# Transformer stack with attention, recurrent, state-space and gated feed-forward layers

A Trainium2 kernel in Tile, and a series of changes to it. Each change is traced through the code, then its result is given.

The kernel runs 256 tokens through attention, feed-forward, recurrent and state-space layers, fully unrolled in Python. Weight tiles are loaded by DMA, split into a high and a low `F32R` part in the `wp` pool, and multiplied mostly into PSUM tiles of tag `pg`; other products use the banks of tag `pa`. Most intermediates share the 56 slots of tag `s`. Side work is written as generators in `self.tasks`, which `tick` advances by one step between weight tiles and `finish` drains, so the yields fix the order in which instructions are issued. The framework tracks every tile access in that order, places the semaphores, and gives the slots of a tag in the order of first writes.

## The inputs

The reference program's inputs, by name, type and shape:

~~~text
x: float32 [1, 256, 2048]
norm_mix: float32 [2, 2048]
norm_ffn: float32 [2, 2048]
attn_w_qkv: float32 [1, 2048, 3072]
attn_q_gain: float32 [1, 128]
attn_k_gain: float32 [1, 128]
attn_w_o: float32 [1, 2048, 2048]
rnn_w_in: float32 [1, 2048, 4096]
rnn_conv_w: float32 [1, 4, 2048]
rnn_conv_b: float32 [1, 2048]
rnn_w_a: float32 [1, 2, 8, 256, 256]
rnn_b_a: float32 [1, 2, 2048]
rnn_w_i: float32 [1, 2, 8, 256, 256]
rnn_b_i: float32 [1, 2, 2048]
rnn_lambda: float32 [1, 2, 2048]
rnn_w_out: float32 [1, 2048, 2048]
ffn_w_gate: float32 [2, 2048, 5632]
ffn_w_up: float32 [2, 2048, 5632]
ffn_w_down: float32 [2, 5632, 2048]
c_2: float32 [1, 2048]
w_ada_2: float32 [1, 2048, 12288]
b_ada_2: float32 [1, 12288]
g_pre_mix_2: float32 [1, 2048]
g_post_mix_2: float32 [1, 2048]
w_in_2: float32 [1, 2048, 2304]
attn_sinks_2: float32 [1, 16]
lam_re_2: float32 [1, 64, 64]
lam_im_2: float32 [1, 64, 64]
log_step_2: float32 [1, 64]
ssm_b_re_2: float32 [1, 64, 64, 16]
ssm_b_im_2: float32 [1, 64, 64, 16]
ssm_c_re_2: float32 [1, 64, 16, 64]
ssm_c_im_2: float32 [1, 64, 16, 64]
ssm_d_2: float32 [1, 64, 16]
w_glu_2: float32 [1, 1024, 1024]
g_attn_out_2: float32 [1, 1024]
g_ssm_out_2: float32 [1, 1024]
w_out_2: float32 [1, 2048, 2048]
g_pre_ffn_2: float32 [1, 2048]
g_post_ffn_2: float32 [1, 2048]
w_up_2: float32 [1, 2048, 11264]
conv_w_2: float32 [1, 3, 11264]
conv_b_2: float32 [1, 11264]
w_down_2: float32 [1, 5632, 2048]
~~~

## The kernel

This version passes the check below. Parts that the changes do not touch are left out, as marked.

~~~python
from contextlib import ExitStack
import numpy as np
import concourse.bass as bass
import concourse.tile as tile
from concourse import mybir
F32 = mybir.dt.float32
F32R = mybir.dt.float32r
I32 = mybir.dt.int32
AF = mybir.ActivationFunctionType
ALU = mybir.AluOpType
AX = mybir.AxisListType
PSUM = bass.MemoryType.PSUM
DRAM = bass.MemoryType.DRAM
T = 256
D = 2048
DFF = 5632
EPS = 1e-6
NKT = 4
MUL, ADD, SUB, MAX, BYP = ALU.mult, ALU.add, ALU.subtract, ALU.max, ALU.bypass
VEC = [
    ("norm_mix0", 16), ("norm_mix1", 16), ("norm_ffn0", 16), ("norm_ffn1", 16),
    ("conv_w", 64), ("conv_b", 16), ("b_a", 32), ("b_i", 32), ("lam", 32),
# ... lines 23 to 27 left out
VOFF = {}
# ... lines 29 to 32 left out
NVEC = _o
WEIGHTS = ["wqkv", "wo", "wg0", "wu0", "wd0", "wrin", "wgt", "wrout", "wg1", "wu1", "wd1",
# ... lines 35 to 43 left out
    return out
class Build:
    def __init__(self, ctx, tc, A):
        self.tc, self.nc, self.A = tc, tc.nc, A
        e = ctx.enter_context
        self.cp = e(tc.tile_pool(name="cp", bufs=1))
        self.wp = e(tc.tile_pool(name="wp", bufs=4))
        self.sp = e(tc.tile_pool(name="sp", bufs=1))
        self.pg = e(tc.tile_pool(name="pg", bufs=2, space=PSUM))
        self.pa = e(tc.tile_pool(name="pa", bufs=4, space=PSUM))
        self.dp = e(tc.tile_pool(name="dp", bufs=1, space=DRAM))
        self.tasks = []
        self.before_cast = self.last_cast = None
        self.n_col = 0
        self.cur_set, self.run_head, self.run, self.last = None, None, [], None
    def slot(self, name, shape=(128, 2, 256), dtype=F32):
        return self.sp.tile(list(shape), dtype, tag="s", name=name, bufs=56)
    def half(self, name, shape=(128, 1, 256), dtype=F32):
        return self.sp.tile(list(shape), dtype, tag="h", name=name, bufs=11)
    def small(self, name, n):
        return self.sp.tile([128, n], F32, tag=f"m{n}", name=name, bufs=8)
    def const(self, name, shape, dtype=F32):
        return self.cp.tile(list(shape), dtype, tag=name, name=name, bufs=1)
    def col(self, n):
        self.n_col += 1
        return self.const(f"col{self.n_col}", [128, n])
    def bank(self, name="pa"):
        return self.pa.tile([128, 512], F32, tag="pa", name=name)
    def vec(self, name, i=0, n=None):
        o, w = VOFF[name]
        return self.vecs[:, o + i:o + (w if n is None else i + n)]
    def tt(self, out, a, b, op, eng=None):
        return (eng or self.nc.vector).tensor_tensor(out=out, in0=a, in1=b, op=op)
    def ts(self, out, a, s1, op0, s2=None, op1=None, eng=None):
        if op1 is None:
            (eng or self.nc.vector).tensor_scalar(out=out, in0=a, scalar1=s1, scalar2=None, op0=op0)
        else:
            (eng or self.nc.vector).tensor_scalar(out=out, in0=a, scalar1=s1, scalar2=s2, op0=op0, op1=op1)
    def stt(self, out, a, s, b, op0, op1):
        return self.nc.vector.scalar_tensor_tensor(out=out, in0=a, scalar=s, in1=b, op0=op0, op1=op1)
    SETS = {
        "natural_log_exp_and_others": (AF.Ln, AF.Exp),
        "exp_and_others": (AF.Exp, AF.Tanh),
        "sigmoid_and_others": (AF.Sigmoid, AF.Tanh),
# ... lines 88 to 91 left out
    ANY = (AF.Copy, AF.Identity, AF.Square)
    def act(self, out, in_, func, **kw):
        if func in self.ANY:
            self.last = self.nc.scalar.activation(out=out, in_=in_, func=func, **kw)
            return self.last
        if self.cur_set is None or func not in self.SETS[self.cur_set]:
            self.use_set(next(n for n, f in self.SETS.items() if func in f))
        i = self.nc.scalar.activation(out=out, in_=in_, func=func, **kw)
        self.after(i, self.run_head)
        self.run.append(i)
        return i
    def after(self, a, b):
        self.tc.add_manual_dep(a.ins, b.ins.name, mybir.DependencyInfo(
            mybir.DependencyClass.NoSync, mybir.DependencyReason.DATA), reason="table set")
# ... lines 106 to 112 left out
    def mm(self, out, lhsT, rhs, start=True, stop=True, **kw):
        self.nc.tensor.matmul(out, lhsT, rhs, start=start, stop=stop, **kw)
    def mm3(self, out, wh, wl, x, start, stop):
        self.mm(out, wh, x[:, 0, :], start=start, stop=False)
        self.mm(out, wh, x[:, 1, :], start=False, stop=False)
        self.mm(out, wl, x[:, 0, :], start=False, stop=stop)
    def spawn(self, g, now=True):
        if now:
            try:
                next(g)
            except StopIteration:
                return g
        self.tasks.append(g)
        return g
    def tick(self):
        for g in list(self.tasks):
            try:
                next(g)
# ... lines 131 to 133 left out
    def finish(self, *gs):
        for g in gs:
            for _ in g:
                pass
            if g in self.tasks:
                self.tasks.remove(g)
    LOAD_AHEAD, SPLIT_AHEAD, KEPT = 5, 3, 4
    def plan_weights(self):
        A = self.A
        S = []
        def add(key, aps, k0, k1, width=256, kept=0):
            seq = []
            tiles = ktiles(k0, k1, 1024 // width)
            K = []
            for i, (a, b) in enumerate(tiles):
                for bi, ap in enumerate(aps):
                    e = (ap[:, a:b, :], b - a, width, i >= len(tiles) - kept)
                    (K if e[3] else S).append(e)
                    seq.append((bi, a, b))
            for i, e in enumerate(K):
                S.insert(len(S) - 2 * (len(K) - i) + 1, e)
            self.plan.append((key, len(aps), seq))
        def out_gemm(key, w, k0, k1, kept=0):
            for j in range(4):
                add((key, j), [w[j]], k0, k1, 512, kept if j == 3 else 0)
        def ffn(l):
            for h in range(2):
                for b in self.FFN_BLOCKS[h]:
                    add(("g", l, b), [A[f"wg{l}"][b]], 0, 16, 512)
                    add(("u", l, b), [A[f"wu{l}"][b]], 0, 16, 512)
                out_gemm(("d", l, h), A[f"wd{l}"], 24 * h, (24, 44)[h], self.KEPT if l and h else 0)
# ... lines 165 to 203 left out
    def load_w(self, parts=1):
        ap, n, w, _ = self.S[self.n_load]
        t = self.wp.tile([128, 1024 // w, w], F32, tag="wr", name="wr", bufs=4)
# ... lines 207 to 211 left out
    def split_w(self):
# ... lines 213 to 226 left out
        wh = self.wp.tile([128, 1024 // w, w], F32R, tag="wh", name="wh")
        wl = self.wp.tile([128, 1024 // w, w], F32R, tag="wl", name="wl")
# ... lines 229 to 260 left out
    def gemm(self, key, xs):
        k, nb, seq = self.plan[self.n_gemm]
        assert k == key, (k, key)
        self.n_gemm += 1
        ps = [self.pg.tile([128, 2, 512], F32, tag="pg", name="pg") for _ in range(nb)]
        lo, hi = seq[0][1], seq[-1][2]
        for bi, a, b in seq:
            wh, wl = self.next_w()
            steps = [(m, kc, slice(m * 128, (m + 1) * 128)) for m in range(2) for kc in range(a, b)]
            for m, kc, c in steps:
                self.mm(ps[bi][:, m, :], wh[:, kc - a, c], xs[kc].rearrange("p a t -> p (a t)"),
                        start=(kc == lo), stop=False)
            for m, kc, c in steps:
                self.mm(ps[bi][:, m, 0:256], wl[:, kc - a, c], xs[kc][:, 0, :],
                        start=False, stop=(kc == hi - 1))
            self.tick()
        return ps
    def gemm_t(self, key, xs, kbase=0, half=None):
# ... lines 279 to 281 left out
        if half:
            P = [self.bank("ph") for _ in range(2)]
        else:
            ps = self.pg.tile([128, 2, 512], F32, tag="pg", name="pg")
            P = [ps[:, t, :] for t in range(2)]
        lo, hi = seq[0][1], seq[-1][2]
        def run(a, b, wh, wl, ts):
            def w(v, kc):
                return v[kc - a] if isinstance(v, list) else v[:, kc - a, :]
# ... lines 291 to 313 left out
    def gemm_t2(self, key, xs, at, before):
# ... lines 315 to 317 left out
        ps = [self.pg.tile([128, 2, 512], F32, tag="pg", name="pg") for _ in range(2)]
# ... lines 319 to 344 left out
    def tstat(self):
        return {"ss": self.col(8), "n": D}
    def tstat_add(self, s, j, t, x):
        sq = self.slot("sq", (128, 512))
        self.act(sq, x, AF.Square, accum_out=s["ss"][:, 4 * t + j:4 * t + j + 1])
    def tstat_rs(self, s, keep_v=False):
        v = self.col(2)
        self.nc.vector.tensor_reduce(out=v, in_=s["ss"].rearrange("p (t j) -> p t j", t=2), axis=AX.X, op=ADD)
# ... lines 353 to 357 left out
    def tstat_rs_t(self, s, t):
        r, v, h, y = (self.col(1) for _ in range(4))
        if t == 0:
            s["rs"] = self.col(2)
        self.nc.vector.tensor_reduce(out=r, in_=s["ss"][:, 4 * t:4 * t + 4], axis=AX.X, op=ADD)
        self.act(y, r, AF.Ln, scale=1.0 / s["n"], bias=self.epsc)
        self.act(y, y, AF.Exp, scale=-0.5)
        self.ts(v, r, 1.0 / s["n"], MUL, EPS, ADD)
        self.tt(h, y, y, MUL)
        self.stt(h, h, -0.5, v, MUL, MUL)
        self.stt(s["rs"][:, t:t + 1], h, 1.5, y, ADD, MUL)
    def rsqrt(self, v, n):
        t, y = self.col(n), self.col(n)
        self.ts(t.bitcast(I32), v.bitcast(I32), 1, ALU.logical_shift_right)
        self.ts(y.bitcast(I32), t.bitcast(I32), -1.0, MUL, float(0x5F3759DF), ADD)
        for _ in range(3):
            self.tt(t, y, y, MUL)
            self.stt(t, t, -0.5, v, MUL, MUL)
            self.stt(y, t, 1.5, y, ADD, MUL)
        return y
    def stat(self, n, pairs):
        return {"acc": None, "n": n, "left": pairs, "sq": None}
    def stat_add(self, s, x, perm=False):
        sq = self.slot("sq")
        for m in range(2):
# ... lines 383 to 397 left out
    def stat_rs(self, s):
        ps = self.bank("psn")
        todo = [s["acc"][:, 0, :], s["sq"][:, 0, :], s["sq"][:, 1, :]]
        for t in range(2):
            for i, sq in enumerate(todo):
                self.mm(ps[:, 2 * t:2 * t + 2], sq[:, t * 128:(t + 1) * 128], self.ones[:, 0:2],
                        start=(i == 0), stop=(i == 2))
        v = self.col(2)
        self.ts(v, ps[:, 0:4].rearrange("p (t c) -> p t c", t=2)[:, :, 0], 1.0 / s["n"], MUL, EPS, ADD)
        s["rs"] = self.rsqrt(v, 2)
    def xb(self, j, t):
        return self.xt[t][:, 512 * j:512 * j + 512]
    def turn(self, src, j, fn):
        for f in range(4):
            ps = self.bank("psx")
            for t in range(2):
                self.nc.tensor.transpose(ps[:, t * 128:(t + 1) * 128], src[t][:, f * 128:(f + 1) * 128], self.ident)
            fn(4 * j + f, ps[:, 0:256])
    def split_g(self, g, xc):
        def fn(k, ps):
            xc[k] = self.slot("xc", dtype=F32R)
            self.split_to(xc[k], ps, self.vec(g, k, 1))
        return fn
    RNN_ORDER = [("x", 0), ("x", 1), ("x", 2), ("x", 3), ("g", 0), ("g", 1), ("y", 0), ("g", 2), ("g", 3), ("y", 1),
# ... lines 422 to 453 left out
        def run():
            yield
            yield
            self.tstat_rs(st, **kw)
        return run()
    def setup(self):
        nc, A = self.nc, self.A
        self.x = [self.slot("x") for j in range(8)]
        self.xt = [self.const(f"xt{t}", [128, D]) for t in range(2)]
        self.vecs = self.const("vecs", [128, NVEC])
        self.ct = self.const("ct", [128, 1024])
        self.ones = self.const("ones", [128, 128])
        self.plan_weights()
        self.n_gemm = 0
# ... lines 468 to 472 left out
        for j in range(2, 8):
            nc.sync.dma_start(out=self.x[j], in_=A["x"][j])
            if j in (3, 5):
                self.load_w()
        nc.sync.dma_start(out=self.vecs[:, 16:], in_=A["vecs"][:, 16:])
        nc.sync.dma_start(out=self.ct, in_=A["ct"])
        for t in range(2):
            nc.sync.dma_start(out=self.xt[t], in_=A["xt"][t])
        nc.vector.memset(self.ones, 1.0)
        self.xpad = [self.const(f"xpad{i}", [128, 2, 260]) for i in range(2)]
        for t in self.xpad:
            nc.gpsimd.memset(t, 0.0)
        self.epsc = self.const("epsc", [128, 1])
        nc.vector.memset(self.epsc, EPS)
        self.ident = self.ct[:, 0:128]
        self.mask = self.ct[:, 640:1024]
    def attention(self, xc):
# ... lines 490 to 499 left out
        def norm_rope(ps, cs):
            ss = self.col(8)
            R = []
            for t in range(2):
                p = ps[:, t, :].rearrange("p (h f) -> p h f", h=4)
                def tab(a, n):
                    return cs[:, t, a:a + n].rearrange("p (o f) -> p o f", o=1).to_broadcast([128, 4, n])
                r, u = self.slot("qr", (128, 4, 128)), self.slot("qu", (128, 4, 128))
                self.tt(r, p, tab(0, 128), MUL)
                self.tt(u[:, :, 0:64], p[:, :, 64:128], tab(128, 64), MUL)
                self.tt(u[:, :, 64:128], p[:, :, 0:64], tab(192, 64), MUL)
                sq = self.slot("qsq", (128, 4, 128))
                self.act(sq.rearrange("p h f -> p (h f)"), ps[:, t, :], AF.Square)
                nc.vector.tensor_reduce(out=ss[:, 4 * t:4 * t + 4], in_=sq, axis=AX.X, op=ADD)
                self.tt(r, r, u, ADD, eng=nc.gpsimd)
                R.append(r)
            for t in range(2):
                c = slice(4 * t, 4 * t + 4)
                self.ts(ss[:, c], ss[:, c], 1.0 / 128, MUL, st["epsv"][:, t:t + 1], ADD)
            f = self.rsqrt(ss, 8)
            for t in range(2):
                fb = f[:, 4 * t:4 * t + 4].rearrange("p (h o) -> p h o", o=1).to_broadcast([128, 4, 128])
                self.tt(R[t], R[t], fb, MUL)
            return R
        def to_heads(R, out):
            for q in range(2):
                pst = self.bank("pst")
                for h in range(2):
                    for t in range(2):
                        o = h * 256 + t * 128
                        nc.tensor.transpose(pst[:, o:o + 128], R[t][:, 2 * q + h, :], self.ident)
                d = self.slot("q")
                nc.scalar.copy(out=d.rearrange("p a t -> p (a t)"), in_=pst)
                out.append(d)
        K, V = [], []
        hc = [None] * 16
        PTs = {}
        def ktask(ps):
            R = norm_rope(ps, kcs)
            for _ in range(3):
                yield
            to_heads(R, K)
        def heads(b, ps):
            R = norm_rope(ps, qcs)
            for _ in range(3):
                yield
            Q = []
            to_heads(R, Q)
            yield
            kr = K[b // 2][:, b % 2, :]
            P = []
            for q in Q:
                for hh in range(2):
                    pss = self.bank("psc")
                    for qt in range(2):
                        self.mm(pss[:, qt * 256:(qt + 1) * 256], q[:, hh, qt * 128:(qt + 1) * 128], kr)
                    p3 = pss.rearrange("p (a t) -> p a t", a=2)
                    nm = self.small("nm", 2)
                    nc.vector.tensor_reduce(out=nm, in_=p3, axis=AX.X, op=MAX, negate=True)
                    p = self.slot("P")
                    sm = self.small("sm", 2)
                    for qt in range(2):
                        self.act(p[:, qt, :], p3[:, qt, :], AF.Exp, bias=nm[:, qt:qt + 1],
                                 accum_out=sm[:, qt:qt + 1])
                    r = self.small("r", 2)
                    nc.vector.reciprocal(out=r, in_=sm)
                    for qt in range(2):
                        self.ts(p[:, qt, :], p[:, qt, :], r[:, qt:qt + 1], MUL)
                    P.append(p)
                    yield
            for q in range(2):
                for h in (2 * q, 2 * q + 1):
                    pst = self.bank("pst")
                    for kt in range(2):
                        for qt in range(2):
                            o = kt * 256 + qt * 128
                            nc.tensor.transpose(pst[:, o:o + 128], P[h][:, qt, kt * 128:(kt + 1) * 128],
                                                self.ident)
                    pt = self.slot("PT")
                    nc.scalar.copy(out=pt.rearrange("p a t -> p (a t)"), in_=pst)
                    PTs[4 * b + h] = pt
                yield
        def values(ps):
            for t in range(2):
                v = self.slot("vt", (128, 4, 128))
                self.act(v.rearrange("p h f -> p (h f)"), ps[:, t, :], AF.Copy, scale=st["rs"][:, t:t + 1])
                V.append(v)
        def outputs(j):
# ... lines 588 to 592 left out
            for hh in range(2):
                h = 2 * j + hh
                hc[h] = self.slot("hc", dtype=F32R)
                self.split_to(hc[h], pso[:, hh * 256:(hh + 1) * 256])
        def rest():
            yield
            for j in range(8):
# ... lines 600 to 613 left out
        def before():
            self.finish(tasks[4], out)
        return hc, before
    FFN_BLOCKS = (range(0, 6), range(6, 11))
    def ffn(self, l, xc, st, strs, g, st2, xc2, tail=None):
        nc = self.nc
        for half in range(2):
            hc = []
            def gate(ps):
                out = []
                for t in range(2):
                    s = self.slot("ga", (128, 512))
                    self.act(s, ps[:, t, :], AF.Silu, scale=st["rs"][:, t:t + 1])
                    out.append(s)
                return out
            def split(k, ps):
                h = self.slot("hc", dtype=F32R)
                self.split_to(h, ps)
                hc.append(h)
            def up(ps, s):
                for t in range(2):
                    self.stt(s[t], ps[:, t, :], st["rs"][:, t:t + 1], s[t], MUL, MUL)
                yield
                yield
                self.turn(s, 0, split)
                yield
            for b in self.FFN_BLOCKS[half]:
                ps = self.gemm_t(("g", l, b), xc)
                if strs is not None:
                    self.finish(strs)
                    strs = None
                s = gate(ps)
                ps = self.gemm_t(("u", l, b), xc)
                self.spawn(up(ps, s))
            if half == 0:
                self.proj_x(("d", l, 0), hc, 0)
            else:
                if tail:
                    self.use_set("natural_log_exp_and_others")
                return self.proj_x(("d", l, 1), hc, 24, st2, g, xc2, tail)
    def recurrent(self, xc, st, strs, ada):
# ... lines 655 to 659 left out
        self.tt(w[1], w[0], lam, MAX)
        self.act(w[1], w[1], AF.Exp, scale=-1.0)
        self.ts(w[2], w[1], 2.0, ADD)
        nc.vector.reciprocal(out=w[2], in_=w[2])
# ... lines 664 to 670 left out
        self.ts(w[0], w[0], 0.0, MAX)
        self.stt(w[3], w[3], 2.0, w[0], MUL, ADD)
        self.ts(sp8, w[3], 8.0, MUL)
        self.ts(nsp8, w[3], -8.0, MUL)
        xpad = self.xpad
        xv = [None] * 8
        def xin(j, ps):
            X = []
            for t in range(2):
                x = self.slot("xb", (128, 512))
                self.act(x, ps[:, t, :], AF.Copy, scale=st["rs"][:, t:t + 1])
                X.append(x)
            yield
            self.turn(X, j, lambda k, pz: nc.scalar.copy(out=xpad[k // 2 % 2][:, k % 2, 2:258], in_=pz))
            yield
            for n in (2 * j, 2 * j + 1):
                o = xv[n] = self.slot("xv")
                xp = xpad[n % 2]
                for m in range(2):
                    c = 2 * n + m
                    self.act(o[:, m, :], xp[:, m, 0:256], AF.Identity, scale=self.vec("conv_w", c, 1),
                             bias=self.vec("conv_b", c, 1))
                    for k in range(1, 4):
                        self.stt(o[:, m, :], xp[:, m, k:k + 256], self.vec("conv_w", 16 * k + c, 1),
                                 o[:, m, :], MUL, ADD)
                yield
                split_xv(n)
                yield
        G = {}
        XS = {}
        def split_xv(n):
            XS[n] = []
            for m in range(2):
                t = self.slot("xs", dtype=F32R)
                self.split_to(t, xv[n][:, m, :])
                XS[n].append(t)
        def gates(n):
# ... lines 708 to 711 left out
            for d in range(2):
                wh, wl = self.next_w()
                ps = [self.bank("pgt") for _ in range(2)]
                steps = [(g, m, kc) for g in range(2) for m in range(2) for kc in range(2)]
                def part(w, h, first=False, last=False):
                    for g, m, kc in steps:
                        self.mm(ps[g][:, m * 256:(m + 1) * 256], w[:, 2 * g + kc, m * 128:(m + 1) * 128],
# ... lines 719 to 760 left out
        def combine(j, ps):
            Y = []
# ... lines 763 to 767 left out
            yield
            def fn(k, pz):
                h = G[k // 2, "h"][:, k % 2, :]
                self.tt(h, pz, h, MUL)
# ... lines 772 to 774 left out
        for o, n in self.RNN_ORDER:
# ... lines 776 to 783 left out
            if o == "x":
# ... lines 785 to 787 left out
                if n == 1:
                    self.finish(ada)
            else:
                self.finish(rec)
                self.spawn(combine(n, ps))
        return rc
    def ada_task(self, c0, c1):
        nc = self.nc
        cb = []
        for i in range(4):
            t = self.slot("cb", (128, 512))
            nc.sync.dma_start(out=t, in_=self.A["c"][:, 512 * i:512 * i + 512].to_broadcast([128, 512]))
            cb.append(t)
        for _ in range(6):
            yield
        for t in cb:
            self.act(t, t, AF.Silu)
        n = c1 - c0
        part = self.const(f"adap{c0}", [128, n, 4])
        aw = {}
        def load(i):
            if i < 4 * n:
                aw[i] = self.slot("aw", (128, 512))
                nc.sync.dma_start(out=aw[i], in_=self.A["wada"][c0 + i // 4, i % 4])
        load(0)
        load(1)
        for i in range(4 * n):
            load(i + 2)
            t = aw.pop(i)
            nc.vector.scalar_tensor_tensor(out=t, in0=t, scalar=1.0, in1=cb[i % 4], op0=MUL, op1=MUL,
                                           accum_out=part[:, i // 4, i % 4:i % 4 + 1])
            yield
        o = self.ada[:, c0:c1]
        nc.vector.tensor_reduce(out=o, in_=part, axis=AX.X, op=ADD)
        self.tt(o, o, self.vec("b_ada", c0, n), ADD)
    def paced(self, g):
        due = 0.0
        while True:
            due += self.pace
            while due >= 1.0:
                due -= 1.0
                try:
                    next(g)
                except StopIteration:
                    return
            yield
# ... lines 834 to 837 left out
        def V():
            n[0] += 1
            return self.const(f"sv{n[0]}", [128, 32])
# ... lines 841 to 899 left out
    def ssm_task(self):
# ... lines 901 to 903 left out
        self.d_bt = dp.tile([2, 4, 128, 8, 128], F32, name="d_bt")
        self.d_ca = dp.tile([2, 4, 128, 32, 32], F32, name="d_ca")
        self.d_kt = dp.tile([8, 128, 512], F32, name="d_kt")
        self.d_rt = dp.tile([3, 128, 2048], F32, name="d_rt")
# ... lines 908 to 941 left out
        for q in range(4):
            js = slice(8 * q, 8 * q + 8)
            def vb(v):
                return v[:, js].rearrange("p (j a) -> p j a", a=1).to_broadcast([128, 8, 32])
            def H(n):
                return self.half(n, (128, 8, 32))
# ... lines 948 to 956 left out
            B = H("br"), H("bi")
            C = H("cr"), H("ci")
# ... lines 959 to 962 left out
            B = yield from cmul(self.fr, self.fi, B)
# ... lines 964 to 967 left out
            for d in range(4):
                C = yield from cmul(self.ar, self.ai, C, self.slot("cd", (128, 2, 8, 32)) if d < 3 else None)
                Cs.append(C)
                for i in range(2):
                    pool.dma_start(out=self.d_ca[i, d, :, js, :], in_=C[i])
                yield
            for _ in range(8):
                yield
            psk = self.bank("psk").rearrange("p (c d n) -> p c d n", c=2, d=8)
            for d in range(4):
                for jj in range(8):
                    i = jj % 4
                    o = psk[32 * i:32 * i + 32, jj // 4, d, :]
                    self.mm(o, fB[:, jj, :], Cs[d][0][:, jj, :], start=True, stop=False,
                            tile_position=(0, 32 * i))
                    self.mm(o, nB[:, jj, :], Cs[d][1][:, jj, :], start=False, stop=True,
                            tile_position=(0, 32 * i))
                yield
            for cc in range(2):
                c = 2 * q + cc
                k = self.slot("kt", (128, 4, 128))
                pool.memset(k, 0.0)
                yield
                for i in range(4):
                    nc.vector.tensor_copy(out=k[32 * i:32 * i + 32, :, 32 * i:32 * i + 32],
                                          in_=psk[32 * i:32 * i + 32, cc, 0:4, :])
                self.stt(k[:, 0, :], self.ident, self.vec("ssm_d", c, 1), k[:, 0, :], MUL, ADD)
                pool.dma_start(out=self.d_kt[c], in_=k.rearrange("p d n -> p (d n)"))
                yield
            for lag in range(3, -1, -1):
# ... lines 998 to 1007 left out
                if lag:
                    B = yield from cmul(self.ar, self.ai, B)
    def modulated(self, st, rows, sh, hx):
        Y = {}
        def scaled(j, t):
            y = Y[j, t] = self.slot("y", (128, 512))
            self.stt(y, self.xb(j, t), st["rs"][:, t:t + 1], rows[j], MUL, MUL)
# ... lines 1015 to 1020 left out
        def first(t, last=None):
            B = [self.bank("psx") for _ in range(2)]
            P = [B[k % 2][:, 128 * (k // 2):128 * (k // 2) + 128] for k in range(4)]
            for k in range(4):
                self.nc.tensor.transpose(P[k], Y[0, t][:, 128 * k:128 * k + 128], self.ident)
            for k in range(4):
                if t == 0:
                    hx[k] = self.slot("hh", dtype=F32R)
                fn(k, P[k], slice(128 * t, 128 * t + 128), last)
        def rest():
            for j in range(1, 4):
                for t in range(2):
# ... lines 1033 to 1038 left out
    def make_row(self, name, col):
        ps = self.bank("psw")
        self.nc.tensor.transpose(ps[0:16, 0:128], col, self.ident)
        t = self.half("rowt", (16, 128))
        self.nc.scalar.copy(out=t, in_=ps[0:16, 0:128])
        d = self.dp.tile([16, 128], F32, name=name)
        self.nc.gpsimd.dma_start(out=d, in_=t)
        return d
    def load_row(self, d):
# ... lines 1048 to 1053 left out
        return rows
    def gated(self, name, g, i):
        o = self.const(name, [128, 16])
        self.stt(o, self.ada[:, 16 * i:16 * i + 16], 1.0, self.vec(g), ADD, MUL)
        return o
    def mixer2(self, hx, first, rest, d_gg, d_gp):
        nc = self.nc
        u, u4 = [None] * 4, [None] * 4
        def utask(n, ps):
            t = self.slot("ut")
            nc.scalar.copy(out=t, in_=ps[:, :, 256:512])
            o = u[n] = self.slot("u", (128, 2, 4, 64))
            for m in range(2):
                v = "p (k i) -> p i k"
                self.tt(o[:, m], ps[:, m, 0:256].rearrange(v, i=4), t[:, m, :].rearrange(v, i=4), ADD)
            w = u4[n] = self.slot("u4", (128, 2, 4, 64))
            for lag in range(4):
                for g in range(4):
                    nc.scalar.copy(out=w[32 * lag:32 * lag + 32, :, g, :], in_=o[32 * g:32 * g + 32, :, lag, :])
        zc = [None] * 8
        zf = [None] * 4
        def ssm(q):
            R, bt = tabs[q]
            yield
            C, S, D0 = R
            a, b, c, d = (self.slot(n, (128, 8, 64)) for n in "abcd")
            psz = [self.bank("psz").rearrange("p (j k) -> p j k", j=8) for _ in range(2)]
            for i in range(2):
                for jj in range(8):
                    cc, g = jj // 4, jj % 4
                    self.mm(psz[i][:, jj, :], bt[cc, i][:, g, :], u4[q][:, cc, g, :])
            self.tt(a, psz[0], C, MUL)
            self.tt(b, psz[1], S, MUL)
            self.tt(a, a, b, ADD, eng=nc.gpsimd)
            self.tt(c, psz[0], S, MUL)
            self.tt(d, psz[1], C, MUL)
            self.tt(c, c, d, SUB, eng=nc.gpsimd)
            yield
            f = "p j k -> p (j k)"
            D1 = D0.rearrange(f)
            for s, v in ((b, a), (d, c)):
                nc.vector.tensor_tensor_scan(out=s.rearrange(f), data0=D1, data1=v.rearrange(f),
                                             initial=0.0, op0=MUL, op1=ADD)
            yield
            pool = nc.gpsimd
            e, g_ = self.slot("e", (128, 8, 64)), self.slot("g", (128, 8, 64))
            self.tt(a, b, C, MUL)
            self.tt(e, d, S, MUL, eng=pool)
            self.tt(c, d, C, MUL)
            self.tt(g_, b, S, MUL, eng=pool)
            self.tt(a, a, e, ADD)
            self.tt(c, c, g_, SUB)
            X = (a, c)
            yield
            for cc in range(2):
                ci = 2 * q + cc
                kt = self.slot("kt", (128, 4, 128))
                nc.sync.dma_start(out=kt.rearrange("p d n -> p (d n)"), in_=self.d_kt[ci])
                ca = []
                for i in range(2):
                    t = self.slot("ca", (128, 4, 4, 32))
                    nc.sync.dma_start(out=t, in_=self.d_ca[i, :, :, 4 * ci:4 * ci + 4, :]
                                        .rearrange("l p j n -> p l j n"))
                    ca.append(t)
                yield
                yield
                psy = self.bank("psy")
                y3 = psy[:, 0:256].rearrange("p (i k) -> p i k", i=4)
                for dl in range(4):
                    self.mm(y3[:, dl:4, :], kt[:, dl, :], u[q][:, cc, 0:4 - dl, :],
                            start=(dl == 0), stop=True, skip_group_check=True)
                for jj in range(4):
                    for lag in range(4):
                        for i in range(2):
                            self.mm(y3[32 * jj:32 * jj + 32, lag, 1:64], ca[i][:, lag, jj, :],
                                    X[i][:, 4 * cc + jj, 0:63], start=False,
                                    stop=True, skip_group_check=True,
                                    tile_position=(0, 32 * jj))
                if cc == 0:
                    zf[q] = self.slot("zf")
                self.act(zf[q][:, cc, :], psy[:, 0:256], AF.Gelu_apprx_tanh)
                zc[ci] = self.slot("zc", dtype=F32R)
                self.split_to(zc[ci], zf[q][:, cc, :])
                yield
        first(1)
        self.spawn(rest(), False)
        ps, psq = self.gemm(("in2", 4), hx)
        tabs = []
        for q in range(4):
            R = [self.slot(n, (128, 8, 64)) for n in ("rC", "rS", "rD")]
# ... lines 1144 to 1157 left out
        VP = []
# ... lines 1159 to 1173 left out
        def swa(j, q):
            yield
            yield
            P = []
# ... lines 1178 to 1201 left out
            PT = []
# ... lines 1203 to 1211 left out
            pso = self.bank("pso")
            self.mm(pso[:, 0:256], VP[0][:, 0, :], PT[0][:, 0:256], start=True, stop=False)
            self.mm(pso[:, 128:256], VP[0][:, 1, :], PT[0][:, 256:384], start=False, stop=False)
            self.mm(pso[:, 0:256], VP[1][:, 0, :], PT[1][:, 0:256], start=False, stop=False)
            self.mm(pso[:, 128:256], VP[1][:, 1, :], PT[1][:, 256:384], start=False, stop=True)
            if j % 2 == 0:
                self.at = self.slot("at")
            at = self.at
            nc.scalar.copy(out=at[:, j % 2, :], in_=pso[:, 0:256])
            ac[j] = self.slot("ac", dtype=F32R)
            self.split_to(ac[j], at[:, j % 2, :], self.vec("g_attn", j, 1))
            if j % 2 == 1:
# ... lines 1224 to 1226 left out
        for b in range(4):
            if b:
                psq, = self.gemm(("in2", 5 + b), hx)
            q = self.evac(psq, "q2")
            for m in range(2):
                ats.append(self.spawn(swa(2 * b + m, q[:, m, :])))
        sts = []
        for n in range(4):
            ps, = self.gemm(("in2", n), hx)
            utask(n, ps)
            sts.append(self.spawn(ssm(n)))
        self.finish(vt, *ats)
        self.stat_rs(sta)
        mix = {}
        for j in range(4):
            ps = self.gemm_t(("out2a", j), ac)
            for t in range(2):
                mix[j, t] = self.slot("mix", (128, 512))
                self.act(mix[j, t], ps[:, t, :], AF.Copy, scale=sta["rs"][:, t:t + 1])
        self.finish(*sts)
        sts_, sc = self.stat(1024, 4), [None] * 8
        gg = self.load_row(d_gg)
        def glu(b, ps):
# ... lines 1250 to 1253 left out
            for m in range(2):
                k = 2 * b + m
                sc[k] = self.slot("sc", dtype=F32R)
                g = self.vec("g_ssm", k, 1)
                tp = t[:, m, :].rearrange("p (i k) -> p i k", i=4)
                hi = sc[k][:, 0, :].rearrange("p (k i) -> p i k", i=4)
                lo = sc[k][:, 1, :].rearrange("p (k i) -> p i k", i=4)
                self.act(hi, tp, AF.Copy, scale=g)
                self.stt(lo, tp, g, hi.bitcast(F32), MUL, SUB)
        for b in range(4):
            ps, = self.gemm(("glu", b), zc)
# ... lines 1265 to 1267 left out
        def one(j, t, ps):
            m = mix[j, t]
            self.stt(m, ps, sts_["rs"][:, t:t + 1], m, MUL, ADD)
            self.tstat_add(stm, j, t, m)
            self.tt(m, m, gg[j], MUL, eng=nc.gpsimd)
        rows = self.load_row(d_gp)
        hx = [None] * 16
        scaled, first, rest = self.modulated(st, rows, self.ada[:, 48:64], hx)
        def half(t, ps):
            one(3, t, ps)
            self.tstat_rs_t(stm, t)
            if t:
                first(0, self.last)
            self.post(mix, stm, t, st)
            self.tstat_rs_t(st, t)
            scaled(0, t)
        def rs_task():
            yield
            yield
            self.stat_rs(sts_)
        strs = self.spawn(rs_task())
        for j in range(3):
            ps = self.gemm_t(("out2b", j), sc, 8)
            if j == 0:
                self.finish(strs)
            for t in range(2):
                one(j, t, ps[:, t, :])
        self.gemm_t(("out2b", 3), sc, 8, half)
        return hx, first, rest
    def post(self, mix, st, t, st2=None):
        for j in range(4):
            x = self.xb(j, t)
            self.stt(x, mix[j, t], st["rs"][:, t:t + 1], x, MUL, ADD)
            if st2 is not None:
                self.tstat_add(st2, j, t, x)
            else:
                (self.nc.scalar if t and j % 2 else self.nc.sync).dma_start(
                    out=self.A["out"][t, :, 512 * j:512 * j + 512], in_=x)
    def ffn2(self, hx, first, rest, d_gg):
        nc = self.nc
        first(1)
        self.spawn(rest(), False)
        xpad = self.xpad
        ff = {}
        stf = self.tstat()
        def conv(b, g, ps):
            t = self.slot("cv")
            nc.scalar.copy(out=t, in_=ps[:, :, 256:512])
            xp = xpad[g]
            self.tt(xp[:, :, 2:258], ps[:, :, 0:256], t, ADD)
            for m in range(2):
                c = 44 * g + 2 * b + m
                self.act(t[:, m, :], xp[:, m, 2:258], AF.Identity, scale=self.vec("conv_w2", 176 + c, 1),
                         bias=self.vec("conv_b2", c, 1))
                for k in (1, 0):
                    self.stt(t[:, m, :], xp[:, m, k:k + 256], self.vec("conv_w2", 88 * k + c, 1),
                             t[:, m, :], MUL, ADD)
            return t
        for half in range(2):
            hc = []
            for b in range(11 * half, 11 * half + 11):
                if b == 0:
                    psv, psg = self.gemm(("ug2", 0), hx)
                    self.use_set("gelu_apprx_tanh_and_others", self.last)
                    v = conv(b, 0, psv)
                else:
                    psv, = self.gemm(("u2", b), hx)
                    v = conv(b, 0, psv)
                    psg, = self.gemm(("g2", b), hx)
                g = conv(b, 1, psg)
                self.act(g, g, AF.Gelu_apprx_tanh)
# ... lines 1339 to 1357 left out
        def last(t, ps):
            add(3, t, ps)
            self.tstat_rs_t(stf, t)
            self.post(ff, stf, t)
# ... lines 1362 to 1367 left out
    def main(self):
# ... lines 1369 to 1387 left out
        def stat_x():
# ... lines 1389 to 1394 left out
            self.tstat_rs(st, keep_v=True)
        self.spawn(stat_x(), False)
        self.ada = self.const("ada", [128, 96])
        self.pace = 0.06
        ada = self.spawn(self.paced(self.ada_task(0, 72)), False)
        hc, before = self.attention(xc)
        st = self.tstat()
        xc = [None] * 16
        self.proj_x("wo", hc, 0, st, "norm_ffn0", xc, pair=(12, before))
        strs = self.spawn(self.stat_task(st))
        self.pace = 1.05
        st2, xc2 = self.tstat(), [None] * 16
        self.ffn(0, xc, st, strs, "norm_mix1", st2, xc2)
        self.pace = 0.5
        strs = self.spawn(self.stat_task(st2))
        rc = self.recurrent(xc2, st2, strs, ada)
        st, xc = self.tstat(), [None] * 16
        self.proj_x("wrout", rc, 0, st, "norm_ffn1", xc)
        strs = self.spawn(self.stat_task(st))
        d_gpm = self.make_row("d_gpm", self.gated("gp_m", "g_pre_mix", 1))
        d_ggm = self.make_row("d_ggm", self.gated("gg_m", "g_post_mix", 2))
        self.pace = 0.45
        ada = self.spawn(self.paced(self.ada_task(72, 96)), False)
        ssm = self.spawn(self.ssm_task())
        st2 = self.tstat()
        rows = {}
        hx = [None] * 16
        scaled, first, rest = self.modulated(st2, rows, self.ada[:, 0:16], hx)
        def half(t):
            if t is None:
                rows.update(enumerate(self.load_row(d_gpm)))
                return
            self.tstat_rs_t(st2, t)
            if t:
                first(0, self.last)
            scaled(0, t)
        self.ffn(1, xc, st, strs, None, st2, None, half)
        self.finish(ssm, ada)
        d_gpf = self.make_row("d_gpf", self.gated("gp_f", "g_pre_ffn", 4))
        d_ggf = self.make_row("d_ggf", self.gated("gg_f", "g_post_ffn", 5))
        hx, first, rest = self.mixer2(hx, first, rest, d_ggm, d_gpf)
        self.ffn2(hx, first, rest, d_ggf)
def build(tc, A):
    with ExitStack() as ctx:
        b = Build(ctx, tc, A)
        b.main()
def pretile(w, n=256):
    k, m = w.shape
    return np.ascontiguousarray(w.reshape(k // 128, 128, m // n, n).transpose(2, 1, 0, 3))
def cols(v):
    return np.asarray(v).reshape(-1, 128).T
ROPE = np.concatenate([np.arange(i, i + 32) for i in (0, 64, 32, 96)])
def host_tables():
    ct = np.zeros((128, 1024), np.float32)
    ct[:, 0:128] = np.eye(128, dtype=np.float32)
    fr = (np.float32(10000.0) ** (-np.arange(32, dtype=np.float32) / np.float32(32))).astype(np.float32)
    t = np.arange(T)
    f = ROPE
# ... lines 1453 to 1464 left out
def prepare(I):
    I = {k: np.asarray(v) for k, v in I.items()}
    A = {}
# ... lines 1468 to 1522 left out
def kernel(**inputs):
    import concourse.bacc as _bacc
    from concourse.bass_utils import run_bass_kernel_spmd as _run
    A = prepare(inputs)
    nc = _bacc.Bacc("TRN2", target_bir_lowering=False, num_devices=1)
    aps, arrays = {}, {}
    for n, a in A.items():
        arrays[f"in_{n}"] = a
        aps[n] = nc.dram_tensor(f"in_{n}", a.shape, mybir.dt.from_np(a.dtype), kind="ExternalInput").ap()
    aps["out"] = nc.dram_tensor("out_0_dram", (2, 128, D), F32, kind="ExternalOutput").ap()
# ... lines 1533 to 1538 left out
~~~

## The check

Each version is built for the chip and then run in the instruction-level simulator with its race detector on. The run must end, and the outputs must be finite and agree with the reference within bounds. A version can fail by a data race (a PSUM bank conflict among them), a semaphore race, a deadlock, NaN or inf, wrong values, a read of memory that it has not written, or a refusal by the build. The simulator fills memory that was never written with NaN and refuses most reads of bytes that still belong to an earlier tile. Tile gives a tile its slot at its first write; tiles of one tag take their slots in the order in which the code first writes them, while other ready work may be reordered; a deadlock over slots is found when the kernel is built.

## Change 1, to the kernel above

~~~diff
--- before.py
+++ after.py
@@ -47,7 +47,7 @@
         self.tc, self.nc, self.A = tc, tc.nc, A
         e = ctx.enter_context
         self.cp = e(tc.tile_pool(name="cp", bufs=1))
-        self.wp = e(tc.tile_pool(name="wp", bufs=4))
+        self.wp = e(tc.tile_pool(name="wp", bufs=3))
         self.sp = e(tc.tile_pool(name="sp", bufs=1))
         self.pg = e(tc.tile_pool(name="pg", bufs=2, space=PSUM))
         self.pa = e(tc.tile_pool(name="pa", bufs=4, space=PSUM))
@@ -59,7 +59,7 @@
     def slot(self, name, shape=(128, 2, 256), dtype=F32):
         return self.sp.tile(list(shape), dtype, tag="s", name=name, bufs=56)
     def half(self, name, shape=(128, 1, 256), dtype=F32):
-        return self.sp.tile(list(shape), dtype, tag="h", name=name, bufs=11)
+        return self.sp.tile(list(shape), dtype, tag="h", name=name, bufs=14)
     def small(self, name, n):
         return self.sp.tile([128, n], F32, tag=f"m{n}", name=name, bufs=8)
     def const(self, name, shape, dtype=F32):
@@ -137,7 +137,7 @@
                 pass
             if g in self.tasks:
                 self.tasks.remove(g)
-    LOAD_AHEAD, SPLIT_AHEAD, KEPT = 5, 3, 4
+    LOAD_AHEAD, SPLIT_AHEAD, KEPT = 4, 2, 4
     def plan_weights(self):
         A = self.A
         S = []
@@ -479,7 +479,7 @@
         for t in range(2):
             nc.sync.dma_start(out=self.xt[t], in_=A["xt"][t])
         nc.vector.memset(self.ones, 1.0)
-        self.xpad = [self.const(f"xpad{i}", [128, 2, 260]) for i in range(2)]
+        self.xpad = [self.const(f"xpad{i}", [128, 2, 260]) for i in range(4)]
         for t in self.xpad:
             nc.gpsimd.memset(t, 0.0)
         self.epsc = self.const("epsc", [128, 1])
@@ -681,11 +681,11 @@
                 self.act(x, ps[:, t, :], AF.Copy, scale=st["rs"][:, t:t + 1])
                 X.append(x)
             yield
-            self.turn(X, j, lambda k, pz: nc.scalar.copy(out=xpad[k // 2 % 2][:, k % 2, 2:258], in_=pz))
+            self.turn(X, j, lambda k, pz: nc.scalar.copy(out=xpad[k // 2 % 4][:, k % 2, 2:258], in_=pz))
             yield
             for n in (2 * j, 2 * j + 1):
                 o = xv[n] = self.slot("xv")
-                xp = xpad[n % 2]
+                xp = xpad[n % 4]
                 for m in range(2):
                     c = 2 * n + m
                     self.act(o[:, m, :], xp[:, m, 0:256], AF.Identity, scale=self.vec("conv_w", c, 1),
@@ -1313,7 +1313,7 @@
         def conv(b, g, ps):
             t = self.slot("cv")
             nc.scalar.copy(out=t, in_=ps[:, :, 256:512])
-            xp = xpad[g]
+            xp = xpad[2 * g + b % 2]
             self.tt(xp[:, :, 2:258], ps[:, :, 0:256], t, ADD)
             for m in range(2):
                 c = 44 * g + 2 * b + m
~~~

The change cuts the `wp` pool to three buffers, raises tag `h` to fourteen, lowers `LOAD_AHEAD` and `SPLIT_AHEAD` by one each, and spreads both convolutions over four `xpad` tiles. Two things are to be checked: whether three `wh` and `wl` slots hold every split tile still awaiting its matmuls, and whether each convolution reads the `xpad` tile filled for its own block, with zero edge columns.

`wh` and `wl` take the pool default, now three. `gemm` draws one pair from `next_w()` per entry of `seq`, and both matmul loops of that trip read only that pair; `gates` draws one pair per `d`. With `SPLIT_AHEAD` at 2, one pair in use and two ahead make three. A split that waits for a slot waits on matmuls over an earlier pair, which read no later one. The pool gives back 8192 bytes per partition; three `h` tiles and two `xpad` tiles take 3072 + 4160 = 7232.

In `turn`, `fn` gets `4 * j + f`, so `k // 2` is the block number, and copy and taps both use tile `n % 4`. That tile is rewritten four blocks on, where the kernel above rewrites it two blocks on. `conv` writes `xpad[2 * g + b % 2]` and issues all its reads in the same call.

`nc.gpsimd.memset(t, 0.0)` zeroes all four tiles. Writes cover `2:258` and taps read columns 0 to 258, so the edges stay zero.

Verdict: it passes the check.

Result: the version passed the check.

## Change 2, on top of change 1

~~~diff
--- before.py
+++ after.py
@@ -685,7 +685,7 @@
             yield
             for n in (2 * j, 2 * j + 1):
                 o = xv[n] = self.slot("xv")
-                xp = xpad[n % 4]
+                xp = xpad[n % 2]
                 for m in range(2):
                     c = 2 * n + m
                     self.act(o[:, m, :], xp[:, m, 0:256], AF.Identity, scale=self.vec("conv_w", c, 1),
~~~

The change makes the convolution in `xin` read `xpad[n % 2]`, while the copy passed to `turn` still writes `xpad[k // 2 % 4]`. Two things are to be checked: whether `xpad[n % 2]` holds the data of block `n` for every `n` from 0 to 7, and whether all taps of a block are issued before a later `turn` copy overwrites the tile that they read.

`turn` calls `fn(4 * j + f, ...)`, and the copy stores into `xpad[k // 2 % 4]`, so blocks 0 to 7 land in tiles 0, 1, 2, 3, 0, 1, 2, 3. The convolution reads `xpad[n % 2]`, which is tiles 0, 1, 0, 1, 0, 1, 0, 1. The two agree for blocks 0, 1, 4 and 5. Blocks 2, 3, 6 and 7 are stored in tiles 2 and 3, which no tap of `xin` reads any more.

In `recurrent`, tiles 0 and 1 are copied into only by `xin(0)` and `xin(2)`. Whatever the order of taps and copies, neither tile ever holds block 2, 3, 6 or 7. The framework orders each tap against the copies issued around it, so there is no race, and the tiles hold zeros and copied data, so everything stays finite.

`xv[2]`, `xv[3]`, `xv[6]` and `xv[7]` therefore convolve another block's data with their own `conv_w` columns `c = 2 * n + m`. Half of the recurrent channels pass through `split_xv` with wrong numbers, and the output is wrong.

Verdict: it gives wrong values.

Result: the version gave wrong values.

~~~text
output 0 (1, 256, 2048): relative error 3.555e-01 (under 2e-2 is asked for); farthest at (0, 214, 504): 84.53478240966797 for -86.38204956054688
~~~

## Change 3, on top of change 1

This one passes the check and is taken as given; later changes start from it.

~~~diff
--- before.py
+++ after.py
@@ -516,7 +516,12 @@
             for t in range(2):
                 c = slice(4 * t, 4 * t + 4)
                 self.ts(ss[:, c], ss[:, c], 1.0 / 128, MUL, st["epsv"][:, t:t + 1], ADD)
-            f = self.rsqrt(ss, 8)
+            y, h, f = (self.col(8) for _ in range(3))
+            self.act(y, ss, AF.Ln)
+            self.act(y, y, AF.Exp, scale=-0.5)
+            self.tt(h, y, y, MUL)
+            self.stt(h, h, -0.5, ss, MUL, MUL)
+            self.stt(f, h, 1.5, y, ADD, MUL)
             for t in range(2):
                 fb = f[:, 4 * t:4 * t + 4].rearrange("p (h o) -> p h o", o=1).to_broadcast([128, 4, 128])
                 self.tt(R[t], R[t], fb, MUL)
@@ -536,12 +541,12 @@
         PTs = {}
         def ktask(ps):
             R = norm_rope(ps, kcs)
-            for _ in range(3):
+            for _ in range(5):
                 yield
             to_heads(R, K)
         def heads(b, ps):
             R = norm_rope(ps, qcs)
-            for _ in range(3):
+            for _ in range(5):
                 yield
             Q = []
             to_heads(R, Q)
@@ -971,7 +976,8 @@
                 for i in range(2):
                     pool.dma_start(out=self.d_ca[i, d, :, js, :], in_=C[i])
                 yield
-            for _ in range(8):
+                yield
+            for _ in range(4):
                 yield
             psk = self.bank("psk").rearrange("p (c d n) -> p c d n", c=2, d=8)
             for d in range(4):
@@ -1067,14 +1073,23 @@
                 v = "p (k i) -> p i k"
                 self.tt(o[:, m], ps[:, m, 0:256].rearrange(v, i=4), t[:, m, :].rearrange(v, i=4), ADD)
             w = u4[n] = self.slot("u4", (128, 2, 4, 64))
-            for lag in range(4):
-                for g in range(4):
-                    nc.scalar.copy(out=w[32 * lag:32 * lag + 32, :, g, :], in_=o[32 * g:32 * g + 32, :, lag, :])
+            def copies(lags):
+                for lag in lags:
+                    for g in range(4):
+                        nc.scalar.copy(out=w[32 * lag:32 * lag + 32, :, g, :], in_=o[32 * g:32 * g + 32, :, lag, :])
+            if n == 3:
+                copies(range(4))
+                return
+            yield
+            copies((0, 1))
+            yield
+            copies((2, 3))
         zc = [None] * 8
         zf = [None] * 4
         def ssm(q):
             R, bt = tabs[q]
-            yield
+            for _ in range(1 if q == 3 else 4):
+                yield
             C, S, D0 = R
             a, b, c, d = (self.slot(n, (128, 8, 64)) for n in "abcd")
             psz = [self.bank("psz").rearrange("p (j k) -> p j k", j=8) for _ in range(2)]
@@ -1233,7 +1248,7 @@
         sts = []
         for n in range(4):
             ps, = self.gemm(("in2", n), hx)
-            utask(n, ps)
+            self.spawn(utask(n, ps))
             sts.append(self.spawn(ssm(n)))
         self.finish(vt, *ats)
         self.stat_rs(sta)
@@ -1282,8 +1297,8 @@
             self.tstat_rs_t(st, t)
             scaled(0, t)
         def rs_task():
-            yield
-            yield
+            for _ in range(4):
+                yield
             self.stat_rs(sts_)
         strs = self.spawn(rs_task())
         for j in range(3):
@@ -1414,7 +1429,17 @@
         d_gpm = self.make_row("d_gpm", self.gated("gp_m", "g_pre_mix", 1))
         d_ggm = self.make_row("d_ggm", self.gated("gg_m", "g_post_mix", 2))
         self.pace = 0.45
-        ada = self.spawn(self.paced(self.ada_task(72, 96)), False)
+        D = {}
+        def condition():
+            yield from self.paced(self.ada_task(72, 96))
+            for name, g, i in (("gp_f", "g_pre_ffn", 4), ("gg_f", "g_post_ffn", 5)):
+                D[name] = self.gated(name, g, i)
+            yield
+            yield
+            for name in D:
+                D[name] = self.make_row("d_" + name, D[name])
+                yield
+        ada = self.spawn(condition(), False)
         ssm = self.spawn(self.ssm_task())
         st2 = self.tstat()
         rows = {}
@@ -1430,10 +1455,8 @@
             scaled(0, t)
         self.ffn(1, xc, st, strs, None, st2, None, half)
         self.finish(ssm, ada)
-        d_gpf = self.make_row("d_gpf", self.gated("gp_f", "g_pre_ffn", 4))
-        d_ggf = self.make_row("d_ggf", self.gated("gg_f", "g_post_ffn", 5))
-        hx, first, rest = self.mixer2(hx, first, rest, d_ggm, d_gpf)
-        self.ffn2(hx, first, rest, d_ggf)
+        hx, first, rest = self.mixer2(hx, first, rest, d_ggm, D["gp_f"])
+        self.ffn2(hx, first, rest, D["gg_f"])
 def build(tc, A):
     with ExitStack() as ctx:
         b = Build(ctx, tc, A)
~~~

## Change 4, on top of change 3

~~~diff
--- before.py
+++ after.py
@@ -1429,17 +1429,7 @@
         d_gpm = self.make_row("d_gpm", self.gated("gp_m", "g_pre_mix", 1))
         d_ggm = self.make_row("d_ggm", self.gated("gg_m", "g_post_mix", 2))
         self.pace = 0.45
-        D = {}
-        def condition():
-            yield from self.paced(self.ada_task(72, 96))
-            for name, g, i in (("gp_f", "g_pre_ffn", 4), ("gg_f", "g_post_ffn", 5)):
-                D[name] = self.gated(name, g, i)
-            yield
-            yield
-            for name in D:
-                D[name] = self.make_row("d_" + name, D[name])
-                yield
-        ada = self.spawn(condition(), False)
+        ada = self.spawn(self.paced(self.ada_task(72, 96)), False)
         ssm = self.spawn(self.ssm_task())
         st2 = self.tstat()
         rows = {}
@@ -1455,8 +1445,10 @@
             scaled(0, t)
         self.ffn(1, xc, st, strs, None, st2, None, half)
         self.finish(ssm, ada)
-        hx, first, rest = self.mixer2(hx, first, rest, d_ggm, D["gp_f"])
-        self.ffn2(hx, first, rest, D["gg_f"])
+        d_gpf = self.make_row("d_gpf", self.gated("gp_f", "g_pre_ffn", 4))
+        d_ggf = self.make_row("d_ggf", self.gated("gg_f", "g_post_ffn", 5))
+        hx, first, rest = self.mixer2(hx, first, rest, d_ggm, d_gpf)
+        self.ffn2(hx, first, rest, d_ggf)
 def build(tc, A):
     with ExitStack() as ctx:
         b = Build(ctx, tc, A)
~~~

The change removes `condition`, spawns the paced `ada_task(72, 96)` directly, and builds `d_gpf` and `d_ggf` after `self.finish(ssm, ada)`. Two things are to be checked: whether the columns of `self.ada` that `gated` reads for `gp_f` and `gg_f` are all written by then, and whether both `make_row` stores reach DRAM before the row loads in `mixer2` and `ffn2` read them.

`gated` reads `self.ada[:, 16 * i:16 * i + 16]`: columns 64 to 79 for `gp_f` and 80 to 95 for `gg_f`. Columns 0 to 71 come from `ada_task(0, 72)`, which `recurrent` drains with `self.finish(ada)` at `n == 1`. Columns 72 to 95 come from `ada_task(72, 96)`, whose last two lines write `self.ada[:, c0:c1]`. `ada` is now its paced generator. `finish` runs `for _ in g` to the end, and `paced` returns only when the inner task stops, so all 32 columns are issued before `gated`.

`make_row` transposes the columns, copies them to `rowt` and stores them by DMA into a `dp` tile named `d_gpf` or `d_ggf`. `mixer2` and `ffn2` are called afterwards with those tiles. The page "DMA: Bandwidth & Descriptors" of the Trainium skill states that two DMAs are ordered only by waiting on the first one's completion semaphore. The DRAM tile is tracked like any other, so each row load gets that wait.

`ssm_task` is drained by then, and each `rowt` slot is freed by its own store.

Verdict: it passes the check.

Result: the version passed the check.
